# A change to a kernel

A Trainium2 kernel in raw Bass. Each change is traced through the code before it is run; then its result is given, and at the end why.

## The inputs

From the reference program:

~~~python
D_MODEL = 1024
BATCH = 1
SEQ = 256
DEPTH = 1
PLE_DIM = 256
EPS = 1e-6
GLA_HEADS = 4
GLA_DK = 128
GLA_DV = 256
GLA_QK_W = GLA_HEADS * GLA_DK
GLA_V_W = GLA_HEADS * GLA_DV
GLA_RANK = 16
GLA_TAU = 16.0
GLA_CHUNK = 64
ATT_GROUPS = ((128, 1), (512, 4), (2048, 16))
ATT_HEADS_PER_GROUP = 4
ATT_HEAD_DIM = 64
ATT_HEADS = ATT_HEADS_PER_GROUP * len(ATT_GROUPS)
ATT_W = ATT_HEADS * ATT_HEAD_DIM
ATT_OUT_W = ATT_HEADS_PER_GROUP * ATT_HEAD_DIM
ROT_DIM = ATT_HEAD_DIM // 4
ROPE_THETA = 500000.0
N_EXPERTS = 32
TOP_K = 4
D_EXPERT = D_MODEL
SWIGLU_ALPHA = 1.702
SWIGLU_LIMIT = 7.0
IN_SPLITS = (GLA_QK_W, GLA_QK_W, GLA_V_W, GLA_V_W, 2 * GLA_RANK, ATT_W, ATT_W, ATT_W, D_MODEL, D_MODEL)
IN_COLS = sum(IN_SPLITS)
kernel_name = 'hybrid_gla_dilated_moe_encoder'
_drawn_inputs = setup_inputs
def setup_inputs(seed: int = 0) -> dict:
    key = jax.random.key(seed)
    ks = jax.random.split(key, 24)
    f32 = jnp.float32
    nrm = lambda kk, shape, scale: jax.random.normal(kk, shape, f32) * scale
    gain = lambda kk, shape: 1.0 + 0.02 * jax.random.normal(kk, shape, f32)
    return {
        'x': nrm(ks[0], (BATCH, SEQ, D_MODEL), 1.0),
        'p': nrm(ks[1], (DEPTH, BATCH, SEQ, PLE_DIM), 1.0),
        'positions': jnp.tile(jnp.arange(SEQ, dtype=jnp.int32)[None, :], (BATCH, 1)),
        'norm_mix': gain(ks[2], (DEPTH, D_MODEL)),
        'w_in': nrm(ks[3], (DEPTH, D_MODEL, IN_COLS), D_MODEL ** -0.5),
        'gla_fgate_up': nrm(ks[4], (DEPTH, 2, GLA_RANK, GLA_QK_W), GLA_RANK ** -0.5),
        'gla_fgate_bias': nrm(ks[5], (DEPTH, 2, GLA_QK_W), 0.1),
        'gla_out_norm': gain(ks[6], (DEPTH, GLA_HEADS, GLA_DV)),
        'w_branch_gla': nrm(ks[7], (DEPTH, GLA_V_W, D_MODEL), GLA_V_W ** -0.5),
        'w_branch_attn': nrm(ks[8], (DEPTH, ATT_OUT_W, D_MODEL), ATT_OUT_W ** -0.5),
        'w_out': nrm(ks[9], (DEPTH, D_MODEL, D_MODEL), D_MODEL ** -0.5),
        'norm_ffn': gain(ks[10], (DEPTH, D_MODEL)),
        'router_w': nrm(ks[11], (DEPTH, D_MODEL, N_EXPERTS), D_MODEL ** -0.5),
        'router_b': nrm(ks[12], (DEPTH, N_EXPERTS), 0.01),
        'expert_w1': nrm(ks[13], (DEPTH, N_EXPERTS, D_MODEL, 2 * D_EXPERT), D_MODEL ** -0.5),
        'expert_b1': nrm(ks[14], (DEPTH, N_EXPERTS, 2 * D_EXPERT), 0.01),
        'expert_w2': nrm(ks[15], (DEPTH, N_EXPERTS, D_EXPERT, D_MODEL), D_EXPERT ** -0.5),
        'expert_b2': nrm(ks[16], (DEPTH, N_EXPERTS, D_MODEL), 0.01),
        'norm_ple': gain(ks[17], (DEPTH, D_MODEL)),
        'ple_gate_w': nrm(ks[18], (DEPTH, D_MODEL, D_MODEL), D_MODEL ** -0.5),
        'ple_proj': nrm(ks[19], (DEPTH, PLE_DIM, D_MODEL), PLE_DIM ** -0.5),
        'norm_final': gain(ks[20], (D_MODEL,)),
    }
def setup_inputs(seed=0):
    import zlib
    import numpy as np
    out = dict(_drawn_inputs(seed))
    spreads = {}
    factors = {'gla_out_norm': 3.437,
     'expert_b1': 8.0,
     'expert_b2': 8.0,
     'norm_ple': 152.118,
     'norm_final': 25.695}
    for name, (base, spread) in spreads.items():
        noise = np.random.default_rng([zlib.crc32(name.encode()), seed]).standard_normal(out[name].shape)
        drawn = base * np.exp(spread * noise) if base else spread * noise
        out[name] = jnp.asarray(drawn.astype(out[name].dtype))
    for name, factor in factors.items():
        out[name] = (out[name] * factor).astype(out[name].dtype)
    return out
~~~

## The kernel

This version passes the check below. Parts that the changes do not touch are left out, as marked.

~~~python
from contextlib import ExitStack
import math
import numpy as np
import concourse.bass as bass
from concourse import mybir
F32 = mybir.dt.float32
BF16 = mybir.dt.bfloat16
I32 = mybir.dt.int32
U32 = mybir.dt.uint32
ALU = mybir.AluOpType
ACT = mybir.ActivationFunctionType
AX = mybir.AxisListType.X
P = 128
D = 1024
SEQ = 256
NT = SEQ // P
KC = D // P
EPS = 1e-6
BANK = 512
GH, DK, DV = 4, 128, 256
RANK = 16
TAU = 16.0
CH = 64
NCH = SEQ // CH
AH, HD, GROUPS = 4, 64, 3
AHEADS = AH * GROUPS
AW = AHEADS * HD
ROT = HD // 4
HALF = ROT // 2
THETA = 500000.0
NEG = -1e30
PLE = 256
NE, TOPK = 32, 4
CAP = 64
PAIRS = NE // 2
PASSES = SEQ // CAP
ALPHA, LIMIT = 1.702, 7.0
WSLOTS1, WSLOTS2 = 8, 4
WSLOTS = WSLOTS1 + WSLOTS2
TWICE = 2
USES = WSLOTS - 2
C_Q, C_K = 0, GH * DK
C_V = C_K + GH * DK
C_R = C_V + GH * DV
C_LOW = C_R + GH * DV
C_QA = C_LOW + 2 * RANK
C_VA = C_QA + 2 * AW
C_GA = C_VA + AW
C_GB = C_GA + D
SLABS = [(C_LOW, 2 * RANK, True), (C_Q, 512, True), (C_K, 512, True), (C_V, 512, False), (C_V + 512, 512, False),
# ... lines 51 to 53 left out
DVE_SLABS = (0, 3, 4, 8, 9, 10, 11)
def emptied(i):
    mine = i in DVE_SLABS
    return mine, sum((j in DVE_SLABS) == mine for j in range(i + 1))
def build(nc, x, p, positions, norm_mix, w_in, fgate_up, fgate_bias, out_norm, w_gla, w_att, w_out, norm_ffn,
          router_w, router_b, w1, b1, w2, b2, norm_ple, ple_gate_w, ple_proj, norm_final, out):
    with ExitStack() as ctx:
        def sb(name, shape, dt=F32):
            return ctx.enter_context(nc.sbuf_tensor(name, shape, dt))
        def sem(name):
            return ctx.enter_context(nc.semaphore(name))
        RING = sb("RING", [P, WSLOTS, 2048])
        ringf = RING[:, :, :].rearrange("p s n -> p (s n)")
        AREA = sb("AREA", [P, 96 * 256])
        def at(kib, n):
            return AREA[:, kib * 256:kib * 256 + n]
        def slot(i, n, base=0):
            return ringf[:, i * 2048 + base:i * 2048 + base + n]
        SLAB = [slot(8 + 2 * b, 4096).rearrange("p (k n) -> p k n", k=KC) for b in range(2)]
        W_OUT = slot(8, KC * D).rearrange("p (k n) -> p k n", k=KC)
        W_A = slot(0, KC * D).rearrange("p (k n) -> p k n", k=KC)
        DH = 2 * GH
        G_B0 = slot(0, 2048)
        G_B1 = slot(1, 2048)
        QT_ = slot(2, 2048)
        KT_ = slot(3, 2048)
        QIN = slot(4, 2048)
        KST = slot(5, 2048)
        G_E = slot(6, 2048)
        G_D = slot(7, 2048)
        RESET = slot(4, DH // 2 * SEQ)
        IOT = slot(5, 2 * 256).bitcast(I32).rearrange("p (t j) -> p t j", t=2)
        IOT2 = slot(5, 2 * 256, 512).bitcast(I32).rearrange("p (t j) -> p t j", t=2)
        KSTOK = G_E.rearrange("p (t f) -> p t f", t=NT)
        b3 = lambda v: v.rearrange("p (f s) -> p f s", s=SEQ)
        STATE = [G_D[:, i * DV:(i + 1) * DV] for i in range(8)] + [G_B0[:, i * DV:(i + 1) * DV] for i in range(8)] \
            + [G_B1[:, i * DV:(i + 1) * DV] for i in range(8)]
        QKAT = slot(4, 12 * SEQ).rearrange("p (c s) -> p c s", s=SEQ)
        SCO = [slot(4, 768, 3072), slot(4, 768, 3840)]
        PROB = [slot(4, 768, 4608), slot(4, 768, 5376)]
        PT = slot(4, 6 * SEQ, 6144).rearrange("p (c s) -> p c s", s=SEQ)
        YAT = slot(4, 2 * SEQ, 7680).rearrange("p (c s) -> p c s", s=SEQ)
        X = at(0, 2048).rearrange("p (t d) -> p t d", t=NT)
        H = at(8, 2048).rearrange("p (t d) -> p t d", t=NT)
        HT = at(16, 2048).rearrange("p (k s) -> p k s", k=KC)
        QK_T = at(24, 2048)
        YT = at(24, 2048).rearrange("p (k s) -> p k s", k=KC)
        V = at(32, 2048).rearrange("p (t d) -> p t d", t=NT)
        R = at(40, 2048).rearrange("p (t d) -> p t d", t=NT)
        GA = at(48, 2048).rearrange("p (k s) -> p k s", k=KC)
        GB = at(56, 2048).rearrange("p (k s) -> p k s", k=KC)
        QKA = at(64, 3072).rearrange("p (t f) -> p t f", t=NT)
        VA = at(76, 1536).rearrange("p (t f) -> p t f", t=NT)
        AM = at(82, 1536).bitcast(I32).rearrange("p (t j) -> p t j", t=NT)
        W_B = at(88, 2048).rearrange("p (k n) -> p k n", k=2)
        ROTB = [at(8 + 2 * i, 384).rearrange("p (t h j) -> p t h j", t=NT, j=HALF) for i in range(4)]
        JUNK = at(16, 2048)
        YJUNK = at(8, 2048)
        W1 = [[slot(k, 2048) for k in range(WSLOTS1)], [at(16, 2048), at(24, 2048)] + [slot(k, 2048) for k in range(2, WSLOTS1)]]
        W2 = [[at(32 + 8 * f, 2048) for f in range(WSLOTS2)], [slot(WSLOTS1 + f, 2048) for f in range(WSLOTS2)]]
        W_G = at(32, KC * D).rearrange("p (k n) -> p k n", k=KC)
        B1S = at(40, 2048)
        B1P = at(64, 1024).bitcast(BF16)
        HTE = at(68, 1024).rearrange("p (k s) -> p k s", k=KC)
        GT = at(72, 512).rearrange("p (e t s) -> p e t s", e=2, t=NT)
        GD = at(74, 512).rearrange("p (e t f) -> p e t f", e=2, t=NT)
        GATE, SIG, UP = at(76, 512), at(78, 512), at(80, 512)
        HITS = at(76, NT * TOPK * NE)
        A, AT, OUTE = at(82, 512), at(84, 512), at(86, 512)
        PTOK = at(84, 512).rearrange("p (t d) -> p t d", t=NT)
        PTT = at(86, 512).rearrange("p (k s) -> p k s", k=2)
        PP = at(88, 2048).rearrange("p (t d) -> p t d", t=NT)
        W_P = at(24, 2048).rearrange("p (k n) -> p k n", k=2)
        NF = at(76, 1024)
        LPART = at(82, SEQ)
        ONEHOT = sb("ONEHOT", [P, NT, 2, CAP])
        IDENT = sb("IDENT", [P, P])
        ONES = sb("ONES", [P, P])
        TRI = sb("TRI", [P, P])
        MF = sb("MF", [P, CH])
        MB = sb("MB", [P, CH])
        IOS = sb("IOS", [P, CAP])
        IO32 = sb("IO32", [P, NE])
        UB = sb("UB", [NE, D])
        VEC = slot(6, P)[0:40, :]
        COL = sb("COL", [P, 40])
        RW = sb("RW", [P, KC, NE])
        RB = sb("RB", [1, NE])
        RBB = sb("RBB", [P, NE])
        SEL4 = sb("SEL4", [P, NE])
        LOWT = sb("LOWT", [2 * RANK, SEQ])
        DEC = sb("DEC", [P, DH * NCH])
        ST = sb("ST", [P, 512])
        SS = sb("SS", [P, 16])
        POSI = sb("POSI", [P, NT], I32)
        POSF = sb("POSF", [P, NT])
        INVF = sb("INVF", [P, HALF])
        ANG = sb("ANG", [P, 2, NT * HALF])
        TRN = sb("TRN", [P, 2, NT * HALF])
        TURN_I = sb("TURN_I", [P, 2, NT * HALF], I32)
        CS = sb("CS", [P, 2, NT * HALF])
        MX = sb("MX", [P, 4 * 8])
        LOG = sb("LOG", [P, NT, NE])
        TOP = sb("TOP", [P, NT, 8])
        TOPI = sb("TOPI", [P, NT, 8], U32)
        TOPF = sb("TOPF", [P, NT, 8])
        TW = sb("TW", [P, NT, 8])
        GATES = sb("GATES", [P, NT, NE])
        SEL = sb("SEL", [P, NT, NE])
        RANKS = sb("RANKS", [P, NT, NE])
        GATT = sb("GATT", [NE, SEQ])
        CNT = sb("CNT", [P, 1])
        CNTI = sb("CNTI", [P, 1], I32)
        SELT = sb("SELT", [P, NE], BF16)
        SELE = sb("SELE", [P, 2, CAP], BF16)
        SELI = sb("SELI", [P, 2, NE], I32)
        PS = ctx.enter_context(nc.psum_tensor("PS", [P, 8, BANK], F32))
        def bank(i, n=BANK, base=0):
            return PS[:, i, base:base + n]
        def pair(i):
            return PS[:, i:i + 2, :].rearrange("p b n -> p (b n)")
        dve_step, act_step, pool_step = sem("dve_step"), sem("act_step"), sem("pool_step")
        x_in = [sem("x_in0"), sem("x_in1")]
        vec_in, small_in, pos_in = sem("vec_in"), sem("small_in"), sem("pos_in")
        slab_in = [sem("slab_in0"), sem("slab_in1")]
        wa_in, wb_in, wout_in, p_in, b1_in, b2_in = (sem(n) for n in ("wa_in", "wb_in", "wout_in", "p_in", "b1_in", "b2_in"))
        wg_in, nf_in, u_in, out_written = sem("wg_in"), sem("nf_in"), sem("u_in"), sem("out_written")
        u_zero, ones_set, iotas = sem("u_zero"), sem("ones_set"), sem("iotas")
        squares, h_ready, turned, turn_read = sem("squares"), sem("h_ready"), sem("turned"), sem("turn_read")
        inv_ready, rms_ready = sem("inverse_ready"), sem("rms_ready")
        vec_turned, cols_ready = sem("vec_turned"), sem("cols_ready")
        slab_done, slab_act, slab_dve, sil = sem("slab_done"), sem("slab_emptied_act"), sem("slab_emptied_dve"), sem("r_sigmoid")
        z_done, z_read, z_abs, lse_part, g_cum = sem("z_done"), sem("z_read"), sem("z_abs"), sem("z_log"), sem("g_cum")
# ... lines 187 to 195 left out
        mix_done, x_mixed = sem("mix_done"), sem("x_mixed")
        p_turned, ptt_ready, pp_done, pp_ready = sem("p_turned"), sem("ptt_ready"), sem("pp_done"), sem("pp_ready")
        log_done, log_read, logits_max, top_exp = sem("log_done"), sem("log_read"), sem("top_ready"), sem("top_exp")
        sel_ready, rank_done, gatt_done, gatt_ready, b2_done = (sem(n) for n in ("sel_ready", "rank_done", "gatt_done", "gatt_ready", "b2_done"))
        flag_ready, b1p_ready, bias_done = sem("flag_ready"), sem("b1p_ready"), sem("bias_done")
        land1 = [[sem(f"w1_land{s}") for s in range(WSLOTS1)]]
        land1.append([sem(f"w1_land{s}_1") for s in range(TWICE)] + land1[0][TWICE:])
# ... lines 203 to 210 left out
        def steps(eng, own):
            count = {}
            def step(ins, s=own):
                count[s.name] = count.get(s.name, 0) + 1
                ins.then_inc(s, 1)
                eng.wait_ge(s, count[s.name])
            return step
        def past(eng, s, n):
            if not isinstance(n, int) or n > 0:
                eng.wait_ge(s, n)
        def runtime_pass(eng, body):
            body(0)
            eng.wait_ge(flag_ready, 1)
            most = eng.value_load(CNTI[0:1, 0:1], min_val=0, max_val=SEQ)
            with eng.If(most > CAP):
                with eng.Fori(1, PASSES) as q:
                    body(q)
            eng.nop()
        block = ctx.enter_context(nc.Block())
        @block.sync
        def _(eng):
            for t in range(NT):
                eng.dma_start(X[:, t, :], x[0, t * P:(t + 1) * P, :]).then_inc(x_in[t], 16)
            def load_slab(i):
                c0, w, _ = SLABS[i]
                if i == 1:
                    eng.wait_ge(vec_in, 80)
                if i >= 2:
                    eng.wait_ge(slab_done, i - 1)
                eng.dma_start(SLAB[i % 2][:, :, 0:w], w_in[0, :, c0:c0 + w].rearrange("(k p) n -> p k n", p=P)
                              ).then_inc(slab_in[i % 2], 16)
            def load_w1(e, half, n, slots):
                for k in slots:
                    before = n - (2 if k < TWICE else 1)
                    if not isinstance(n, int) or before >= 0:
                        if k == WSLOTS1 - 1:
                            eng.wait_ge(hid_done, before + 1)
                        else:
                            eng.wait_ge(w_used, before * USES + k + 1)
                    eng.dma_start(W1[half][k], w1[0, e, k * P:(k + 1) * P, :]).then_inc(land1[half][k], 16)
            def load_w2(e, half, n, slots):
                for f in slots:
                    if f == WSLOTS2 - 1:
                        past(eng, oe_done, n - 1)
                    elif not isinstance(n, int) or n > 0:
                        eng.wait_ge(w_used, (n - 2) * USES + WSLOTS1 + f)
                    eng.dma_start(W2[half][f].rearrange("p (a n) -> p a n", a=2),
                                  w2[0, e, f * 2 * P:(f + 1) * 2 * P, :].rearrange("(a p) n -> p a n", p=P)
                                  ).then_inc(land2[half][f], 16)
# ... lines 260 to 275 left out
            eng.wait_ge(a_done, 4)
            eng.dma_start(W_P, ple_proj[0].rearrange("(k p) n -> p k n", p=P)).then_inc(p_in, 16)
            eng.wait_ge(att_masked, AH * NT)
            eng.dma_start(PTOK, p[0, 0].rearrange("(t p) d -> p t d", p=P)).then_inc(p_in, 16)
# ... lines 280 to 288 left out
            def experts(q):
                if isinstance(q, int):
                    eng.wait_ge(part_done, 1)
                    load_w1(1, 1, 1, [0])
                    load_w1(1, 1, 1, range(2, 6))
                    eng.wait_ge(pp_done, 2)
                    load_w1(1, 1, 1, (1, 6, 7))
                with eng.Fori(2 if isinstance(q, int) else 0, NE - 1, 2) as first:
                    if not isinstance(q, int):
                        eng.wait_ge(wg_in, q * 16)
                    for e in range(2):
                        n = q * NE + first + e
                        load_w1(first + e, e, n, range(8))
                        load_w2(first + e, e, n, range(4))
                eng.wait_ge(oe_done, q * NE + NE - 1)
                eng.dma_start(W_G, ple_gate_w[0].rearrange("(k p) n -> p k n", p=P)).then_inc(wg_in, 16)
            runtime_pass(eng, experts)
            eng.wait_ge(x_final, 1)
            eng.dma_start(NF, norm_final.rearrange("(a n) -> a n", a=1).to_broadcast([P, D])).then_inc(nf_in, 16)
            for n in range(2 * NT):
                t, cols = n // 2, slice(n % 2 * 512, n % 2 * 512 + 512)
                eng.wait_ge(fin_ready, n + 1)
                eng.dma_start(out[0, t * P:(t + 1) * P, cols], X[:, t, cols]).then_inc(out_written, 16)
            eng.wait_ge(out_written, 16 * 2 * NT)
        @block.gpsimd
        def _(eng):
            step = steps(eng, pool_step)
            step(eng.memset(UB[:, :], 0.0), u_zero)
            step(eng.memset(IDENT[:, :], 0.0))
            step(eng.memset(ONES[:, :], 1.0), ones_set)
            step(eng.memset(TRI[:, :], 1.0))
            step(eng.memset(MF[:, :], 1.0))
# ... lines 321 to 345 left out
        def _(eng):
            step = steps(eng, act_step)
            act = eng.activation
            def sum_squares(col, junk, n, ready=None):
                step(act(MX[:, 31:32], ONES[:, 0:1], ACT.Sqrt))
                for t in range(NT):
                    if ready:
                        eng.wait_ge(*ready[t])
                    step(act(junk[:, t * D:(t + 1) * D], X[:, t, :], ACT.Square, accum_out=SS[:, col + t:col + t + 1]), squares)
                eng.wait_ge(inv_ready, n)
                step(act(SS[:, col:col + NT], SS[:, col:col + NT], ACT.Sqrt), rms_ready)
            for i, v in enumerate((norm_mix[0], norm_ffn[0], norm_ple[0], out_norm[0].rearrange("a b -> (a b)"),
                                   fgate_bias[0].rearrange("a b -> (a b)"))):
                eng.dma_start(VEC[8 * i:8 * i + 8, :], v.rearrange("(k p) -> k p", p=P)).then_inc(vec_in, 16)
# ... lines 360 to 364 left out
            for d in range(2):
                eng.dma_start(UB[RANK * d:RANK * d + RANK, 512 * d:512 * d + 512], fgate_up[0, d]).then_inc(u_in, 16)
            eng.dma_start(RW[:, :, :], router_w[0].rearrange("(k p) n -> p k n", p=P)).then_inc(small_in, 16)
            eng.dma_start(RB[:, :], router_b).then_inc(small_in, 16)
            eng.wait_ge(ang_ready, 1)
            step(act(CS[:, :, :], ANG[:, :, :], ACT.Sin), trig)
            def slab_banks(i):
                eng.wait_ge(slab_done, i + 1)
                return 2 * (i % 2)
# ... lines 374 to 401 left out
            for n in range(4):
                t, d = n // 2, n % 2
                eng.wait_ge(kst_turned, n + 1)
                if n == 0:
                    eng.wait_ge(expd_used, 2)
                step(act(KSTOK[:, t, d * 512:d * 512 + 512], bank(6 + n % 2), ACT.Copy), kstok_ready)
            for i in (10, 11):
                b = slab_banks(i)
# ... lines 410 to 417 left out
            eng.wait_ge(inv_ready, 2)
            step(act(SS[:, 4:4 + NT * GH], SS[:, 4:4 + NT * GH], ACT.Sqrt), rms_ready)
            b = slab_banks(12)
            step(act(GA[:, 0:4, :].rearrange("p k s -> p (k s)"), pair(b), ACT.Sigmoid), slab_act)
            for n in range(6):
                eng.wait_ge(qka_turned, n + 1)
                step(act(QKAT[:, 2 * n:2 * n + 2, :].rearrange("p c s -> p (c s)"), bank(4 + n % 4), ACT.Copy), qkat_ready)
            def gates_a(i):
                b = slab_banks(i)
                dst = (GA, GA, GB, GB)[i - 12][:, 4 * (i % 2):4 * (i % 2) + 4, :]
                step(act(dst.rearrange("p k s -> p (k s)"), pair(b), ACT.Sigmoid), slab_act)
            def soft(h):
                for t in range(NT):
                    u = NT * h + t
                    eng.wait_ge(att_max, u + 1)
                    if h:
                        eng.wait_ge(att_t, u - 1)
                    step(act(PROB[t], SCO[t], ACT.Exp, scale=HD ** -0.5, bias=MX[:, 8 + u:9 + u],
                             accum_out=MX[:, 16 + u:17 + u]), att_exp)
            def pt_copy(h):
                for t in range(NT):
                    eng.wait_ge(att_t, NT * h + t + 1)
                    if h and t == 0:
                        eng.wait_ge(att_o, h)
                    src = PS[:, 4 + 2 * t:6 + 2 * t, :].rearrange("p b n -> p (b n)")[:, 0:768]
                    step(act(PT[:, :, t * P:(t + 1) * P], src.rearrange("p (c i) -> p c i", i=P), ACT.Copy), pt_ready)
            soft(0)
            gates_a(13)
# ... lines 446 to 454 left out
            eng.wait_ge(p_turned, 1)
            step(act(PTT.rearrange("p k s -> p (k s)"), bank(0), ACT.Copy), ptt_ready)
            sum_squares(2, YJUNK, 3, [(x_mixed, 2), (x_mixed, 4)])
            for t in range(NT):
                ins = act(H[:, t, :], X[:, t, :], ACT.Copy, scale=SS[:, 2 + t:3 + t])
            step(ins, h_ready)
            eng.wait_ge(logits_max, 1)
            for t in range(NT):
                ins = act(TW[:, t, 0:TOPK], TOP[:, t, 0:TOPK], ACT.Exp, bias=MX[:, t:t + 1], accum_out=MX[:, 2 + t:3 + t])
            step(ins, top_exp)
            def embedding(t):
                eng.wait_ge(pp_done, t + 1)
                act(PP[:, t, :], pair(6 * t), ACT.Copy).then_inc(pp_ready, 1)
            embedding(0)
            def sigmoid(n):
                eng.wait_ge(gate_in, n)
                past(eng, a_ready, n - 1)
                act(SIG, GATE, ACT.Sigmoid, scale=ALPHA).then_inc(sig_ready, 1)
            def a_copy(n):
                eng.wait_ge(at_done, n)
                past(eng, oe_done, n - 1)
                act(AT, bank(5), ACT.Copy).then_inc(at_ready, 1)
            def out_copy(n):
                eng.wait_ge(oe_done, n)
                past(eng, sc_done, 2 * n - 2)
                act(OUTE, bank(4), ACT.Copy).then_inc(oe_ready, 1)
            def moe(q):
                def one(i):
                    n = (q * PAIRS + i) * 2
                    sigmoid(n + 1)
                    if isinstance(n, int):
                        embedding(1)
                    eng.wait_ge(tg_done, q * PAIRS + i + 1)
                    past(eng, sc_done, 2 * n)
                    act(GT.rearrange("p e t s -> p (e t s)"), bank(4), ACT.Copy).then_inc(gt_ready, 1)
                    a_copy(n + 1)
                    out_copy(n + 1)
                    sigmoid(n + 2)
                    a_copy(n + 2)
                    out_copy(n + 2)
                one(0)
                with eng.Fori(1, PAIRS) as i:
                    one(i)
# ... lines 498 to 500 left out
            for t in range(NT):
                for c in range(2):
                    n = 2 * t + c
                    cols = slice(c * 512, c * 512 + 512)
                    eng.wait_ge(pleg_done, n + 1)
                    step(act(H[:, t, cols], bank(n), ACT.Sigmoid, scale=SS[:, 12 + t:13 + t]), ple_sig)
                    eng.wait_ge(x_final, 2 + n)
                    step(act(H[:, t, cols], X[:, t, cols], ACT.Square, accum_out=SS[:, 4 + n:5 + n]), squares)
                eng.wait_ge(inv_ready, 5 + t)
                step(act(SS[:, 14 + t:15 + t], SS[:, 14 + t:15 + t], ACT.Sqrt), rms_ready)
        @block.vector
        def _(eng):
            step = steps(eng, dve_step)
            tt, ts, stt = eng.tensor_tensor, eng.tensor_scalar, eng.scalar_tensor_tensor
            def invert(s, n):
                step(ts(s, s, 1.0 / n, EPS, ALU.mult, ALU.add))
                step(eng.reciprocal(s, s), inv_ready)
                inverted[0] += 1
                eng.wait_ge(rms_ready, inverted[0])
            inverted = [0]
            def normed(col):
                invert(SS[:, col:col + NT], D)
                for t in range(NT):
                    step(ts(H[:, t, :], X[:, t, :], SS[:, col + t:col + t + 1], None, ALU.mult), h_ready)
            def turn_copy(use, dst, col):
                for j in range(4):
                    eng.wait_ge(turned, 4 * use + j + 1)
                    step(tt(dst[:, 2 * j:2 * j + 2, :], bank(4 + j).rearrange("p (c s) -> p c s", c=2),
                            COL[:, col + 2 * j:col + 2 * j + 2].unsqueeze(2).broadcast_to([P, 2, SEQ]), ALU.mult), turn_read)
# ... lines 530 to 579 left out
            def empty_to(i, dst):
                eng.wait_ge(slab_done, i + 1)
                w = SLABS[i][1]
                for t in range(NT):
                    ins = eng.tensor_copy(dst[:, t, :], bank(2 * (i % 2) + t, w))
                step(ins, slab_dve)
# ... lines 586 to 589 left out
            def difference(refs, sign):
                for d in range(2):
                    b = chunks(G_B1, d)
                    ref = b[:, :, refs[d]:refs[d] + 1].broadcast_to([P, GH * NCH, CH])
                    x0, x1 = (b, ref) if sign > 0 else (ref, b)
                    ins = tt(chunks(G_D, d), x0, x1, ALU.subtract)
                step(ins, diff)
# ... lines 597 to 659 left out
            def softmax_in(h):
                for t in range(NT):
                    u = NT * h + t
                    eng.wait_ge(att_s, u + 1)
                    if h:
                        eng.wait_ge(att_exp, u - 1)
                    src = PS[:, 4 + 2 * t:6 + 2 * t, :].rearrange("p b n -> p (b n)")[:, 0:768]
                    step(eng.copy_predicated(SCO[t], AM[:, t, :].bitcast(U32), src), att_masked)
                    step(eng.reduce_max(MX[:, u:u + 1], SCO[t], AX))
                    step(ts(MX[:, 8 + u:9 + u], MX[:, u:u + 1], -HD ** -0.5, None, ALU.mult), att_max)
            def softmax_out(h):
                for t in range(NT):
                    u = NT * h + t
                    eng.wait_ge(att_exp, u + 1)
                    step(eng.reciprocal(MX[:, 24 + u:25 + u], MX[:, 16 + u:17 + u]))
                    step(ts(PROB[t], PROB[t], MX[:, 24 + u:25 + u], None, ALU.mult), att_prob)
            def ya_copy(h):
                eng.wait_ge(att_o, h + 1)
                rows = slice(HD * (h % 2), HD * (h % 2) + HD)
                step(eng.tensor_copy(YAT[rows, h // 2, :], PS[rows, 6, 0:SEQ]), yat_ready)
            def branch_a(j):
                eng.wait_ge(a_done, j + 1)
                g = GA[:, 2 * j:2 * j + 2, :].rearrange("p c s -> p (c s)")
                step(tt(g, g, bank(j), ALU.mult), a_used)
# ... lines 684 to 725 left out
            def weights():
                eng.wait_ge(top_exp, 1)
                step(eng.reciprocal(MX[:, 4:4 + NT], MX[:, 2:2 + NT]))
                step(tt(TW[:, :, 0:TOPK], TW[:, :, 0:TOPK], MX[:, 4:4 + NT].unsqueeze(2).broadcast_to([P, NT, TOPK]), ALU.mult))
                step(tt(hit, hit, TW[:, :, 0:TOPK].unsqueeze(3).broadcast_to(four), ALU.mult))
                step(eng.reduce_sum(GATES[:, :, :], HITS.rearrange("p (t k e) -> p t e k", t=NT, k=TOPK), AX), gates_ready)
                eng.wait_ge(rank_done, 2)
                step(eng.reduce_max(CNT[:, :], bank(4, NE), AX))
                step(eng.tensor_copy(CNTI[:, :], CNT[:, :]), flag_ready)
            def choose(j):
                step1(tt(ONEHOT[:, :, :, :], IOS[:, :].unsqueeze(1).unsqueeze(1).broadcast_to([P, NT, 2, CAP]),
                         RANKS[:, :, bass.ds(2 * j, 2)].unsqueeze(3).broadcast_to([P, NT, 2, CAP]), ALU.is_equal))
            def step1(ins):
                ins.then_inc(onehot, 1)
            def weigh(j, n):
                eng.wait_ge(onehot, n)
                for e in range(2):
                    ins = tt(GD[:, e, :, :].rearrange("p t (u s) -> p t u s", u=2),
                             ONEHOT[:, :, e, :].unsqueeze(2).broadcast_to([P, NT, 2, CAP]),
                             GATES[:, :, bass.ds(2 * j + e, 1)].unsqueeze(3).broadcast_to([P, NT, 2, CAP]), ALU.mult)
                ins.then_inc(gd_ready, 1)
            def selector(j, n):
                past(eng, bias_done, n)
                eng.tensor_copy(SELE[:, :, :], SELT[:, bass.ds(2 * j, 2)].unsqueeze(2).broadcast_to([P, 2, CAP])
                                ).then_inc(sele_ready, 1)
            def gathered(n):
                eng.wait_ge(ga_done, n)
                tt(HTE, pair(2).rearrange("p (k s) -> p k s", k=KC),
                   COL[:, 8:16].unsqueeze(2).broadcast_to([P, KC, 2 * CAP]), ALU.mult).then_inc(ht_ready, 1)
            def swiglu(n):
                hid = pair(0).rearrange("p (f u) -> p f u", u=2)
                eng.wait_ge(hid_done, n)
                eng.tensor_scalar(GATE, hid[:, :, 0], LIMIT, None, ALU.min).then_inc(gate_in, 1)
                ts(UP, hid[:, :, 1], LIMIT, -LIMIT, ALU.min, ALU.max).then_inc(hid_read, 1)
                eng.wait_ge(hid_read, n)
                stt(out=UP, in0=UP, scalar=1.0, in1=GATE, op0=ALU.add, op1=ALU.mult).then_inc(glu_part, 1)
                eng.wait_ge(glu_part, n)
                eng.wait_ge(sig_ready, n)
                past(eng, at_done, n - 1)
                tt(A, UP, SIG, ALU.mult).then_inc(a_ready, 1)
            def add_x(n, t, b=6):
                eng.wait_ge(sc_done, 2 * n - 1 + t)
                tt(X[:, t, :], X[:, t, :], pair(b), ALU.add).then_inc(x_added, 1)
            def moe(q):
                first = q * PAIRS
                if not isinstance(q, int):
                    ts(IOS[:, :], IOS[:, :], float(CAP), None, ALU.add).then_inc(ios_moved, 1)
                    eng.wait_ge(ios_moved, q)
                    eng.wait_ge(tg_done, first)
                    eng.wait_ge(gd_ready, first)
                choose(0)
                selector(0, 2 * first)
                if isinstance(q, int):
                    weights()
                gathered(first + 1)
                if isinstance(q, int):
                    eng.wait_ge(gatt_done, 1)
                    step(eng.tensor_copy(GATT[:, :], PS[0:NE, 4, 0:SEQ]), gatt_ready)
                weigh(0, first + 1)
                def one(i, begins, last):
                    m = first + i
                    n = 2 * m
                    if not last:
                        eng.wait_ge(ga_done, m + 1)
                        eng.wait_ge(gd_ready, m + 1)
                        choose(i + 1)
                    if not begins:
                        add_x(n, 0)
                        add_x(n, 1)
                    swiglu(n + 1)
                    if not last:
                        eng.wait_ge(tg_done, m + 1)
                        weigh(i + 1, m + 2)
                    if not last:
                        add_x(n + 1, 0)
                        selector(i + 1, n + 2)
                    swiglu(n + 2)
                    if not last:
                        add_x(n + 1, 1)
                        gathered(m + 2)
                    else:
                        add_x(n + 1, 0)
                        add_x(n + 1, 1, 2)
                        add_x(n + 2, 0)
                        add_x(n + 2, 1, 2)
                one(0, True, False)
                with eng.Fori(1, PAIRS - 1) as i:
                    one(i, False, False)
                one(PAIRS - 1, False, True)
# ... lines 815 to 818 left out
            invert(SS[:, 12:12 + NT], D)
            eng.wait_ge(nf_in, 16)
            for t in range(NT):
                for c in range(2):
# ... lines 823 to 835 left out
        def _(eng):
# ... lines 837 to 840 left out
            def turn(use, src):
                for j in range(4):
                    for c in range(2):
                        for t in range(NT):
                            f = (2 * j + c) * P
                            ins = eng.transpose(bank(4 + j, P, c * SEQ + t * P), src[:, t, f:f + P], IDENT[:, :])
                    ins.then_inc(turned, 1)
# ... lines 848 to 872 left out
            for i in range(3):
                slab(i)
            eng.wait_ge(u_in, 32)
            eng.wait_ge(slab_dve, 1)
            for c in range(8):
# ... lines 878 to 958 left out
            def probs(h):
                for t in range(NT):
                    eng.wait_ge(att_prob, NT * h + t + 1)
                    for c in range(6):
                        ins = eng.transpose(PS[:, 4 + 2 * t + c // 4, c % 4 * P:c % 4 * P + P], PROB[t][:, c * P:(c + 1) * P],
                                            IDENT[:, :])
                    ins.then_inc(att_t, 1)
            def head_out(h):
                eng.wait_ge(pt_ready, NT * h + NT)
                if h == 0:
                    eng.wait_ge(slab_dve, 5)
                rows = slice(HD * (h % 2), HD * (h % 2) + HD)
                for c in range(6):
                    head, jt = c // 2 * AH + h, c % 2
                    ins = mm(PS[rows, 6, 0:SEQ], VA[:, jt, head * HD:(head + 1) * HD], PT[:, c, :], start=c == 0, stop=c == 5)
                ins.then_inc(att_o, 1)
            def branch(j, wv, src, nk, done, half=None):
                for c in (2 * j, 2 * j + 1) if half is None else [2 * j + half]:
                    for k in range(nk):
                        ins = mm(bank(j, SEQ, c % 2 * SEQ), wv[:, k, c * P:(c + 1) * P], src[:, k, :], start=k == 0, stop=k == nk - 1)
                if half != 0:
                    ins.then_inc(done, 1)
            def branch_a(j, half):
                if j % 2 == 0 and half == 0:
                    eng.wait_ge(slab_act, emptied(14 + j // 2)[1])
                if j == 0 and half == 0:
                    eng.wait_ge(wa_in, 16)
                branch(j, W_A, YT, KC, a_done, half)
# ... lines 987 to 1029 left out
            for n in range(4):
                t, c = n // 2, n % 2
                for k in range(KC):
                    if n == 0 and k % 2 == 0:
                        eng.wait_ge(m_ready, k // 2 + 1)
                    ins = mm(bank(4 + n), GA[:, k, t * P:(t + 1) * P], W_OUT[:, k, c * 512:c * 512 + 512], start=k == 0, stop=k == KC - 1)
                ins.then_inc(mix_done, 1)
            eng.wait_ge(small_in, 32)
            mm(bank(2, NE), ONES[0:1, :], RB[:, :], start=True, stop=True)
            eng.wait_ge(x_mixed, 4)
            turn(2, X)
            for i in range(2):
                for g in range(4):
                    k = 2 * g + i
                    eng.wait_ge(turn_read, 9 + g)
                    ins = mm(PS[NE * g:NE * g + NE, 1, 0:SEQ], RW[:, k, :], HT[:, k, :], start=i == 0, stop=i == 1)
            ins.then_inc(part_done, 1)
            eng.wait_ge(part_ready, 1)
            for t in range(NT):
                ins = mm(bank(3, NE, t * NE), LPART[:, t * P:(t + 1) * P], SEL4[:, :], start=True, stop=True)
            ins.then_inc(log_done, 1)
            def embed(t, c):
                for k in range(2):
                    ins = mm(bank(6 * t + c), PTT[:, k, t * P:(t + 1) * P], W_P[:, k, c * 512:c * 512 + 512], start=k == 0, stop=k == 1)
                if c:
                    ins.then_inc(pp_done, 1)
            eng.wait_ge(ptt_ready, 1)
            embed(0, 0)
            eng.wait_ge(sel_ready, 1)
            mm(bank(5, NT * NE), TRI[:, :], SEL[:, :, :].rearrange("p t e -> p (t e)"), start=True, stop=False)
            mm(bank(5, NE, NE), ONES[:, :], SEL[:, 0, :], start=False, stop=True).then_inc(rank_done, 1)
            for t in range(NT):
                ins = mm(bank(4, NE), ONES[:, :], SEL[:, t, :], start=t == 0, stop=t == NT - 1)
            ins.then_inc(rank_done, 1)
            def gather(n, chunks):
                if chunks[0] == 0:
                    eng.wait_ge(onehot, n)
                    past(eng, ht_ready, n - 1)
                for k in chunks:
                    for t in range(NT):
                        ins = mm(PS[:, 2 + k // 4, k % 4 * P:k % 4 * P + P], H[:, t, k * P:(k + 1) * P],
                                 ONEHOT[:, t, :, :].rearrange("p e s -> p (e s)"), start=t == 0, stop=t == NT - 1)
                if chunks[-1] == KC - 1:
                    ins.then_inc(ga_done, 1)
            def bias(n, e, m):
                eng.wait_ge(sele_ready, m)
                past(eng, hid_read, n - 1)
                for c in range(4):
                    h = CAP * (c // 2)
                    ins = mm(PS[h:h + CAP, c % 2, :], SELE[:, e, :], B1P[:, c * 512:c * 512 + 512], start=True, stop=False)
                ins.then_inc(bias_done, 1)
            def hidden(n, e, m, between={}):
                for k in range(KC):
                    if k in between:
                        scatter(*between[k])
                    eng.wait_ge(land1[e][k], (m if k < TWICE else n) * 16)
                    for c in (0, 2, 1, 3):
                        h = CAP * (c // 2)
                        ins = mm(PS[h:h + CAP, c % 2, :], HTE[:, k, e * CAP:(e + 1) * CAP], W1[e][k][:, c * 512:c * 512 + 512],
                                 start=False, stop=k == KC - 1)
                    if k < KC - 1:
                        ins.then_inc(w_used, 1)
                ins.then_inc(hid_done, 1)
            def down(n, e, m):
                eng.wait_ge(at_ready, n)
                for f in range(KC):
                    if f % 2 == 0:
                        eng.wait_ge(land2[e][f // 2], m * 16)
                    for h in range(2):
                        ins = mm(PS[CAP * h:CAP * h + CAP, 4, :], AT[:, f % 4 * P + f // 4 * CAP:f % 4 * P + f // 4 * CAP + CAP],
                                 W2[e][f // 2][:, f % 2 * D + h * 512:f % 2 * D + h * 512 + 512], start=f == 0, stop=f == KC - 1)
                    if f % 2 and f < KC - 1:
                        ins.then_inc(w_used, 1)
                ins.then_inc(oe_done, 1)
            def turn_a(n):
                eng.wait_ge(a_ready, n)
                past(eng, at_ready, n - 1)
                for c in range(4):
                    ins = eng.transpose(bank(5, P, c * P), A[:, c * P:(c + 1) * P], IDENT[:, :])
                ins.then_inc(at_done, 1)
            def scatter(n, e, t, b=6):
                eng.wait_ge(oe_ready, n)
                if b == 6:
                    past(eng, x_added, 2 * n - 2 + t)
                first = isinstance(n, int) and n == 1
                for h in range(2):
                    if first:
                        if h == 0:
                            eng.wait_ge(b2_in, 16)
                            eng.wait_ge(pp_ready, 2)
                        mm(bank(6 + h), GATT[:, t * P:(t + 1) * P], UB[:, h * 512:h * 512 + 512], start=True, stop=False)
                for h in range(2):
                    ins = mm(bank(b + h), GT[CAP * h:CAP * h + CAP, e, t, :], OUTE[CAP * h:CAP * h + CAP, :], start=not first, stop=True)
                ins.then_inc(sc_done, 1)
            def moe(q):
                first = q * PAIRS
                if isinstance(q, int):
                    embed(0, 1)
                    eng.wait_ge(h_ready, 3)
                gather(first + 1, range(KC))
                if isinstance(q, int):
                    eng.wait_ge(gates_ready, 1)
                    eng.wait_ge(flag_ready, 1)
                    for t in range(NT):
                        ins = eng.transpose(PS[0:NE, 4, t * P:(t + 1) * P], GATES[:, t, :], IDENT[:, :])
                    ins.then_inc(gatt_done, 1)
                    eng.wait_ge(b1p_ready, 3)
                    eng.wait_ge(pp_ready, 1)
                bias(2 * first + 1, 0, first + 1)
                def one(i, begins, last):
                    m = first + i
                    n = 2 * m
                    eng.wait_ge(ht_ready, m + 1)
                    hidden(n + 1, 0, m + 1, {} if begins else {2: (n, 1, 0), 5: (n, 1, 1)})
                    if isinstance(m, int) and begins:
                        embed(1, 0)
                        embed(1, 1)
                    eng.wait_ge(gd_ready, m + 1)
                    past(eng, oe_ready, n)
                    if isinstance(m, int):
                        eng.wait_ge(gatt_ready, 1)
                    for e in range(2):
                        for t in range(NT):
                            ins = eng.transpose(bank(4, P, (2 * e + t) * P), GD[:, e, t, :], IDENT[:, :])
                    ins.then_inc(tg_done, 1)
                    if not last:
                        gather(m + 2, range(KC - 2))
                    turn_a(n + 1)
                    bias(n + 2, 1, m + 1)
                    eng.wait_ge(gt_ready, m + 1)
                    down(n + 1, 0, m + 1)
                    hidden(n + 2, 1, m + 1, {} if last else {4: (n + 1, 0, 0)})
                    if not last:
                        gather(m + 2, range(KC - 2, KC))
                        scatter(n + 1, 0, 1)
                    else:
                        scatter(n + 1, 0, 0)
                        scatter(n + 1, 0, 1, 2)
                    turn_a(n + 2)
                    if not last:
                        bias(n + 3, 0, m + 2)
                    eng.wait_ge(oe_ready, n + 1)
                    down(n + 2, 1, m + 1)
                    if last:
                        scatter(n + 2, 1, 0)
                        eng.wait_ge(x_added, 2 * n + 2)
                        scatter(n + 2, 1, 1, 2)
                one(0, True, False)
                with eng.Fori(1, PAIRS - 1) as i:
                    one(i, False, False)
                one(PAIRS - 1, False, True)
                eng.wait_ge(wg_in, (q + 1) * 16)
                eng.nop()
            runtime_pass(eng, moe)
            eng.wait_ge(x_final, 1)
            turn(3, X)
            for n in range(4):
                t, c = n // 2, n % 2
                for k in range(KC):
                    if n == 0 and k % 2 == 0:
                        eng.wait_ge(turn_read, 13 + k // 2)
                    ins = mm(bank(n), HT[:, k, t * P:(t + 1) * P], W_G[:, k, c * 512:c * 512 + 512], start=k == 0, stop=k == KC - 1)
                ins.then_inc(pleg_done, 1)
_INS = ["x", "p", "positions", "norm_mix", "w_in", "gla_fgate_up", "gla_fgate_bias", "gla_out_norm", "w_branch_gla",
        "w_branch_attn", "w_out", "norm_ffn", "router_w", "router_b", "expert_w1", "expert_b1", "expert_w2", "expert_b2",
        "norm_ple", "ple_gate_w", "ple_proj", "norm_final"]
def kernel(**inputs):
    import numpy as _np
# ... lines 1198 to 1202 left out
    for name in _INS:
        a = _np.ascontiguousarray(inputs[name])
        arrays[f"in_{name}"] = a
        args.append(nc.dram_tensor(f"in_{name}", a.shape, _mybir.dt.from_np(a.dtype), kind="ExternalInput").ap())
    args.append(nc.dram_tensor("out_0", (1, SEQ, D), _mybir.dt.float32, kind="ExternalOutput").ap())
# ... lines 1208 to 1211 left out
~~~

## The check

Each version is built for the chip and then run in the instruction-level simulator with its race detector on. The run must end, and the outputs must be finite and agree with the reference within bounds. A version can fail by a data race, a semaphore race, a deadlock, NaN or inf, wrong values, a read of memory that it has not written, or a refusal by the build. The simulator fills memory that was never written with NaN and refuses most reads of bytes that still belong to an earlier tile.

## Change 1, to the kernel above

~~~diff
--- before.py
+++ after.py
@@ -294,15 +294,16 @@
                     eng.wait_ge(pp_done, 2)
                     load_w1(1, 1, 1, (1, 6, 7))
                 with eng.Fori(2 if isinstance(q, int) else 0, NE - 1, 2) as first:
-                    if not isinstance(q, int):
-                        eng.wait_ge(wg_in, q * 16)
                     for e in range(2):
                         n = q * NE + first + e
                         load_w1(first + e, e, n, range(8))
                         load_w2(first + e, e, n, range(4))
                 eng.wait_ge(oe_done, q * NE + NE - 1)
-                eng.dma_start(W_G, ple_gate_w[0].rearrange("(k p) n -> p k n", p=P)).then_inc(wg_in, 16)
+                eng.wait_ge(flag_ready, 1)
             runtime_pass(eng, experts)
+            for k in (0, KC // 2):
+                eng.dma_start(W_G[:, k:k + KC // 2, :], ple_gate_w[0, k * P:(k + KC // 2) * P, :].rearrange("(k p) n -> p k n", p=P)
+                              ).then_inc(wg_in, 16)
             eng.wait_ge(x_final, 1)
             eng.dma_start(NF, norm_final.rearrange("(a n) -> a n", a=1).to_broadcast([P, D])).then_inc(nf_in, 16)
             for n in range(2 * NT):
@@ -504,6 +505,8 @@
                     cols = slice(c * 512, c * 512 + 512)
                     eng.wait_ge(pleg_done, n + 1)
                     step(act(H[:, t, cols], bank(n), ACT.Sigmoid, scale=SS[:, 12 + t:13 + t]), ple_sig)
+                    if c:
+                        step(act(MX[:, 31:32], ONES[:, 0:1], ACT.Sqrt))
                     eng.wait_ge(x_final, 2 + n)
                     step(act(H[:, t, cols], X[:, t, cols], ACT.Square, accum_out=SS[:, 4 + n:5 + n]), squares)
                 eng.wait_ge(inv_ready, 5 + t)
@@ -1178,8 +1181,6 @@
                 with eng.Fori(1, PAIRS - 1) as i:
                     one(i, False, False)
                 one(PAIRS - 1, False, True)
-                eng.wait_ge(wg_in, (q + 1) * 16)
-                eng.nop()
             runtime_pass(eng, moe)
             eng.wait_ge(x_final, 1)
             turn(3, X)
@@ -1188,6 +1189,8 @@
                 for k in range(KC):
                     if n == 0 and k % 2 == 0:
                         eng.wait_ge(turn_read, 13 + k // 2)
+                    if n == 0 and k % 4 == 0:
+                        eng.wait_ge(wg_in, 16 * (k // 4 + 1))
                     ins = mm(bank(n), HT[:, k, t * P:(t + 1) * P], W_G[:, k, c * 512:c * 512 + 512], start=k == 0, stop=k == KC - 1)
                 ins.then_inc(pleg_done, 1)
 _INS = ["x", "p", "positions", "norm_mix", "w_in", "gla_fgate_up", "gla_fgate_bias", "gla_out_norm", "w_branch_gla",
~~~

### Trace

1. The diff, hunk by hunk.
 - Sync, `experts`: drops the `wg_in` wait at the loop head (`q * 16`, passes q ≥ 1 only); replaces the in-body load of `W_G` (AREA 32 to 64 KiB) with `eng.wait_ge(flag_ready, 1)`.
 - Sync, after `runtime_pass`: two loads, `W_G[:, 0:4, :]` and `W_G[:, 4:8, :]`, each adding 16 to `wg_in`.
 - Scalar, tail: a one-column `ACT.Sqrt` from `ONES` into `MX[:, 31:32]` when c is 1, on the engine's `act_step`.
 - Tensor, `moe`: drops the wait on `wg_in` at `(q + 1) * 16` and the `nop`.
 - Tensor, tail: for n = 0, waits `wg_in` ≥ 16 at k = 0 and ≥ 32 at k = 4.

2. Shapes of the new loads. `W_G` is `[128, 8, 1024]` in fp32. Half k = 0 takes rows 0 to 511 of `ple_gate_w[0]`, rearranged to `[128, 4, 1024]`; half k = 4 takes rows 512 to 1023. Destinations are disjoint, 16 KiB each per partition: AREA 32 to 48 KiB and 48 to 64 KiB. Row k*128+p lands at `W_G[p, k, :]`, the same mapping as the single load. Both are plain fp32 copies from the sync queue with a contiguous last dimension, so they are legal there.

3. Do the loads overwrite expert weights still being read? `W2[0]` is `at(32 + 8 * f, 2048)` for f = 0 to 3, exactly the same 32 KiB. Its last reader in pass 0 is `down(n + 1, 0, m + 1)` with n = 30, whose last matmul raises `oe_done` to 31. The body still has `eng.wait_ge(oe_done, q * NE + NE - 1)`, which is 31 for q = 0 and 127 for q = 3. The loads come after the body, or after the last trip of the `Fori`, on the same sequencer. That last `down` is done, so the overwrite closes.

4. Are the later passes safe without the removed loop-head wait? With `W_G` no longer written between passes, the wait protected nothing else in those bytes. At q = 1, first = 0, n is 32. `load_w2` waits `w_used` ≥ 30*10+8+f for f = 0 to 2, and `oe_done` ≥ 31 for f = 3. Each expert adds seven `w_used` in `hidden` and three in `down`, which is `USES` = 10, so expert index 30 reaches 300+7+f+1 when slot f is read. These agree. For a W1 slot k = 2, before = 31 and the wait is 31*10+3, the third increment of expert 31. For k = 0, before = 30 and the wait is 301. For k = 7, `hid_done` ≥ 32. All guard the reader they need.

5. Can `flag_ready` in the body hang or change meaning? It is raised once in `weights()`, which sits in the vector `moe(0)` and does not depend on `oe_done` reaching 31. It is never printed as reset, and `runtime_pass` already waits for the same value. Inside later passes it is met at once. No cycle arises.

6. What went with the tensor engine's removed wait? Before the change it made the engine hold until the whole `W_G` had landed, in every pass. Within a pass no matmul of `moe` reads `W_G`; the sole readers are the tail matmuls, after `x_final`. The expert matmuls wait on `land1` and `land2`. Banks used by the tail follow `eng.wait_ge(x_final, 1)` as before. `runtime_pass` itself still ends with `eng.nop()`. The removal leaves the tail's new waits as the only order between the loads and the matmuls.

7. The added activation. It reads `ONES[:, 0:1]`, set by the memset at the start, and writes `MX[:, 31:32]`. That column was the attention reciprocal for u = 7, but its use in `softmax_out` was long before, and `sum_squares` already writes the same column with the same operand form. `step` waits for its own count on `act_step`, so the neighbouring sigmoid and square stay ordered. No consumer reads the result. sqrt(1) is finite.

8. The new waits on `wg_in`. Lines in question: two consecutive `eng.dma_start(W_G[:, k:k + KC // 2, :], ...).then_inc(wg_in, 16)` with nothing between them, and on the tensor side `eng.wait_ge(wg_in, 16 * (k // 4 + 1))`. Does 16 mean that the first half has landed?
 The Trainium skill's page on DMA says that a DMA spreads over up to 16 engines, each adding 1 when its share lands, and that two DMAs in flight on one semaphore can fill each other's counts. Both access patterns' slowest dimension is the 128 partitions, so each load uses all 16 engines. An engine that is quick may post its +1 for half 0 and its +1 for half 1 while another has posted neither. With ten engines finished with half 0 and six of those finished with half 1, the count is 16 while six shares of half 0 are missing.
 The same page says that completion is not first-in first-out per issuing engine, so the shared sync queue does not close it.

9. Does anything else order the first half before k = 0? The matmul at n = 0, k = 0 reads `W_G[:, 0, 0:512]`. Its other waits are `turn_read` ≥ 13, `x_final` ≥ 1 and the transposes. The sync engine issues both loads before it waits for `x_final` itself, and nothing makes `x_final` depend on `wg_in`. The vector's `nf_in` wait holds the vector engine, not this matmul. So the first half's landing rests on the value 16 alone, and that value can be met by increments of either load. The wait at k = 4 asks for 32, the total of both, and is sound; k = 0 to 3 of n = 0 are exposed.

10. Does passing code resolve such a case the same way elsewhere? The printed lines keep intermediate counts apart: `x_in` is a pair of semaphores for two loads issued together, `slab_in` alternates and slab i+2 waits for `slab_done`, and `land1` has separate names for slots 0 and 1, whose two halves may be in flight together. Where several DMAs that can be in flight together share a name, the printed waits ask for the full sum: `u_in` 32, `small_in` 32, `vec_in` 80, `out_written` 64. The waits on `p_in` are left out. So no printed line supports a partial wait on a shared name with both loads outstanding.

11. Forecast. Buffer reuse, the passes, the flag wait and the activation all close. The remaining fault is the wait for 16 on `wg_in` while two unordered loads of 16 each are outstanding. It is a structural fault present on every schedule that a detector considers, though in time the weights probably land long before the tail and the values would probably be right. The fault is the wait itself, met by either load's increments, so a semaphore race is expected to be reported first; the unordered read of `W_G` is the same fault in data form.

Verdict before the run: it fails with a semaphore race (chance of passing: 17 in 100).

### Result

The version failed with a semaphore race.

~~~text
SemaphoreRace: PE (I-4238) waits for semaphore $116 wg_in >= 16, which can be met by SP (I-578) (incremented it to 16) and also by SP (I-579) (incremented it to 32): on hardware the wait may pass after either.
~~~

## Trying a fix

Step 8 of the trace found it: the tensor engine (PE, I-4238) waits for wg_in >= 16 while SP's I-578 and I-579, the two halves of `W_G`, are both in flight. A repair must order I-579's increments after I-578's sixteen; one sync wait does so without another semaphore.

~~~diff
--- before.py
+++ after.py
@@ -303,4 +303,6 @@
             runtime_pass(eng, experts)
             for k in (0, KC // 2):
+                if k:
+                    eng.wait_ge(wg_in, 16)
                 eng.dma_start(W_G[:, k:k + KC // 2, :], ple_gate_w[0, k * P:(k + KC // 2) * P, :].rearrange("(k p) n -> p k n", p=P)
                               ).then_inc(wg_in, 16)
~~~

The second half is issued only after 16 has arrived, so its increments follow all those that the tensor wait for 16 counts; the wait for 32 still counts both. Only the first load is outstanding at the new wait, and it depends on nothing later, so no deadlock follows. Both halves may still start before `x_final`. The remaining risk is a second fault hidden by the first, in the removed pass waits or the added `ACT.Sqrt`, which the trace found sound. Chance of passing: 90 in 100.

The patched version passed the check.

The pass confirms that ordering the second half's increments after the first half's sixteen satisfies the detector; the patched version was not run on a chip. The patch cures the fault but adds order between disjoint loads, giving up their overlap. That a repair "must order" the two loads is too strict: by the same rule a semaphore for each half, or a wait for 32 before k = 0, would also remove the fault with both loads outstanding. "Only the first load is outstanding" holds for `wg_in` alone: at `oe_done` 31, `load_w1` and `load_w2` transfers for expert 31 may still be in flight.

## Why change 1 failed

The deciding rule rests on the message and the Trainium skill's DMA page. Where two loads share a semaphore, an increment that a wait does not count is safe only if it is ordered after that wait, or after the increments that the wait counted. Before the change each pass made one load, and the tensor engine waited for `(q + 1) * 16` at its end.

On hardware the values could be wrong: the matmuls for k = 0 to 3 of n = 0 could read parts of `W_G` not yet landed. No run shown here measures how often.

The trace in hindsight. The forecast was right, and by the real cause. Steps 8 and 9 decided it and hold. The result settles the doubt left in step 11 about which form the report takes. The remark there that the weights would probably land in time is a guess; step 10 noted that the waits on `p_in` are left out, and the verdict does not rest on them. The patched version's pass brought no second fault to light in the removed waits or the added activation.

To carry over. When two loads share a semaphore, check every wait below the full sum: unless the increments that the wait does not count are ordered after the wait, or after the increments that it counts, a partial count does not say which load landed, even on one issuing queue.
